# Transformer blocks: softmax attention, convolutional feed-forward, gated linear attention, MLP

A Trainium2 kernel in Tile, and a series of changes to it. Each change is traced through the code, then its result is given.

In the projections each float32 operand is split into a rounded `F32R` high part and a low remainder, and `mm3` adds three matmuls for one product; `hi` and `lo` hold the split activations in eight chunks of 128 features. In the attention phase `merge` interleaves Python generators: `modulation`, the attention stream `attn`, and `projections`, which emits `v_proj` for every second pair of heads and `qk_proj` for the next pair. `stage_qk` forms scores and probabilities in `P` tiles, `stage_t` transposes them in granules, `stage_pv` multiplies by `V`, and `stage_y` writes the sum of the result's two halves into `ytile[p]`. Finished pairs below 6 go to `ydram`, and `split_y` later puts every pair's output into `hi` and `lo`, replacing the input. Dependencies between tiles and the limited slots of each tag order the engines, following the order in which the generators emit the code.

## The inputs

The reference program's inputs, by name, type and shape:

~~~text
x: float32 [1, 1024, 1024]
w_in: float32 [1, 1024, 3080]
b_forget: float32 [1, 8]
rel_bias: float32 [1, 8, 257]
w_out: float32 [1, 1024, 1024]
ln1_g: float32 [1, 1024]
ln1_b: float32 [1, 1024]
w_up: float32 [1, 1024, 5632]
conv_w: float32 [1, 3, 5632]
conv_b: float32 [1, 5632]
w_down: float32 [1, 2816, 1024]
ln2_g: float32 [1, 1024]
ln2_b: float32 [1, 1024]
c_2: float32 [1, 1024]
ctx_2: float32 [1, 256, 1024]
c_ctx_2: float32 [1024]
ada_w_2: float32 [1, 1024, 6144]
ada_b_2: float32 [1, 6144]
norm1_g_2: float32 [1, 1024]
norm2_g_2: float32 [1, 1024]
mlp_w1_2: float32 [1, 1024, 4096]
mlp_w2_2: float32 [1, 4096, 1024]
gla_w_in_2: float32 [1, 1024, 3072]
gla_w_a1_2: float32 [1, 2, 1024, 16]
gla_w_a2_2: float32 [1, 2, 16, 512]
gla_b_a_2: float32 [1, 2, 512]
gla_g_head_2: float32 [1, 4, 256]
gla_w_o_2: float32 [1, 1024, 1024]
mlstm_w_up_2: float32 [0, 1024, 4096]
mlstm_conv_w_2: float32 [0, 4, 2048]
mlstm_conv_b_2: float32 [0, 2048]
mlstm_w_qkv_2: float32 [0, 3, 512, 4, 4]
mlstm_w_gate_2: float32 [0, 2, 6144, 8]
mlstm_b_gate_2: float32 [0, 2, 8]
mlstm_g_norm_2: float32 [0, 4, 512]
mlstm_skip_2: float32 [0, 2048]
mlstm_w_down_2: float32 [0, 2048, 1024]
pool_w_2: float32 [0, 4, 256, 256]
pool_b_2: float32 [0, 4, 256]
pool_scale_2: float32 [0, 1024]
final_g_2: float32 [1024]
~~~

## The kernel

This version passes the check below. Parts that the changes do not touch are left out, as marked.

~~~python
from collections import deque
from contextlib import ExitStack
import numpy as np
import concourse.bass as bass
import concourse.tile as tile
from concourse import mybir
from concourse.masks import make_identity
F32 = mybir.dt.float32
F32R = mybir.dt.float32r
BF16 = mybir.dt.bfloat16
AF = mybir.ActivationFunctionType
ALU = mybir.AluOpType
PSUM = bass.MemoryType.PSUM
P = 128
D = 1024
T = 1024
NT = T // P
KD = D // P
BIG = 3.0e38
LN_EPS = 1e-5
EPS = 1e-6
ALPHA = 2.0 ** 0.25
DFF = 2816
NCH = DFF // P
NMLP = 4096 // P
LAG = 1
AHEAD = 3
CTXSHARE = 60000
CTXL = 256
HV = 256
QSC = 128.0 ** -0.5
TAU = 16.0
def drain(gen):
    for _ in gen:
        pass
def merge(gens):
    live = [[g, float(total), 0.0] for g, total in gens]
    while live:
        s = min(live, key=lambda e: e[2] / e[1])
        try:
            s[2] += next(s[0]) or 1.0
        except StopIteration:
            live.remove(s)
def build(tc, I, out, dbg=None, stop=None):
    nc = tc.nc
    PE, ACT, DVE, POOL, SP = nc.tensor, nc.scalar, nc.vector, nc.gpsimd, nc.sync
    ctx = ExitStack()
    def pool(stack, name, bufs, **kw):
        return stack.enter_context(tc.tile_pool(name=name, bufs=bufs, **kw))
    const = pool(ctx, "const", 1)
    actp = pool(ctx, "act", 1)
    rawp = pool(ctx, "wraw", 2)
    wp = pool(ctx, "wsplit", 2)
    banks = {}
    def set_banks(st, n, plan):
        banks.clear()
        for tag, (width, bufs, uses) in plan.items():
            pl = pool(st, f"ps{n}{tag}", bufs, space=PSUM)
            for u in uses.split():
                banks[u] = (pl, tag, 512 * width)
    def acc(use, n=512):
        pl, tag, width = banks[use]
        return pl.tile([P, width], F32, tag=tag, name=use)[:, 0:n]
    ident = const.tile([P, P], F32, name="ident")
    ones = const.tile([P, 1], F32, name="ones")
    mhalf = const.tile([P, 1], F32, name="mhalf")
    POOL.memset(mhalf, -0.5)
    hi = actp.tile([P, KD, T], F32R, name="act_hi")
    lo = actp.tile([P, KD, T], F32R, name="act_lo")
    def split(raw, h, l, scale=None):
        if scale is None:
            ACT.copy(h, raw)
            DVE.tensor_tensor(out=l, in0=raw, in1=h, op=ALU.subtract)
        else:
            ACT.activation(h, raw, AF.Identity, scale=scale)
            DVE.scalar_tensor_tensor(out=l, in0=raw, scalar=scale, in1=h, op0=ALU.mult, op1=ALU.subtract)
    def wlist(name):
        a = I[name]
        n = int(np.prod(a.shape[:-2]))
        if len(a.shape) == 4:
            a = a.rearrange("a b p n -> (a b) p n")
        return [a[i] for i in range(n)]
    def w_get(ap):
        n = ap.shape[-1]
        r = rawp.tile([P, n], F32, tag="raw", name="raw")
        SP.dma_start(out=r, in_=ap)
        h = wp.tile([P, n], F32R, tag="wh", name="wh")
        l = wp.tile([P, n], F32R, tag="wl", name="wl")
        split(r, h, l)
        return h, l
    def mm3(o, ah, al, bh, bl, first, last):
        PE.matmul(out=o, lhsT=ah, rhs=bh, start=first, stop=False)
        PE.matmul(out=o, lhsT=ah, rhs=bl, start=False, stop=False)
        PE.matmul(out=o, lhsT=al, rhs=bh, start=False, stop=last)
    vec = {n: const.tile([P, 8], F32, name=f"v_{n}") for n in ("gs1", "sh1", "gsc", "shc", "gs2", "sh2")}
    ng = const.tile([P, 2, 8], F32, name="ng")
    adab = const.tile([P, 6, 8], F32, name="adab")
    ghead = const.tile([P, 8], F32, name="ghead")
    cs = const.tile([P, 16], F32, name="cs")
    convc = const.tile([P, 2 * NCH, 4], F32, name="convc")
    SP.dma_start(out=convc, in_=I["conv"])
    SP.dma_start(out=ng, in_=I["norms"])
    SP.dma_start(out=adab, in_=I["ada_b_p"])
    SP.dma_start(out=ghead, in_=I["ghead"])
    SP.dma_start(out=cs, in_=I["cs"])
    m2d = tc.dram_tile([P, D], F32, name="m2d")
    m5d = tc.dram_tile([P, D], F32, name="m5d")
    def ada(v, c0, n, ar, ac):
        accs = [ac.tile([P, n], F32, tag="acc", name="ada_acc")]
        if v < 2:
            accs.append(ac.tile([P, n], F32, tag="acc2", name="ada_acc2"))
        for k in range(KD):
            w = ar.tile([P, n], F32, tag="w", name="ada_w")
            SP.dma_start(out=w, in_=I["ada_w"][2 * v + c0 // 512, k][:, c0 % 512:c0 % 512 + n])
            for i, a in enumerate(accs):
                s = cs[:, 8 * i + k:8 * i + k + 1]
                if k == 0:
                    (POOL if v < 2 else DVE).tensor_scalar(out=a, in0=w, scalar1=s, scalar2=0.0, op0=ALU.mult, op1=ALU.add)
                elif v < 2:
                    x = ac.tile([P, n], F32, tag="prod", name="ada_prod", bufs=2)
                    POOL.tensor_scalar(out=x, in0=w, scalar1=s, scalar2=0.0, op0=ALU.mult, op1=ALU.add)
                    POOL.tensor_tensor(out=a, in0=a, in1=x, op=ALU.add)
                else:
                    DVE.scalar_tensor_tensor(out=a, in0=w, scalar=s, in1=a, op0=ALU.mult, op1=ALU.add)
            yield 1
        if v in (2, 5):
            psum = acc("ada", n)
            PE.matmul(out=psum, lhsT=ones.to_broadcast([P, P]), rhs=accs[0], start=True, stop=True)
            o = ac.tile([P, n], F32, tag="acc2", name="ada_o")
            cols = slice(c0, c0 + n)
            SP.dma_start(out=o, in_=I["ada_b"][v:v + 1, cols].to_broadcast([P, n]))
            DVE.tensor_tensor(out=o, in0=o, in1=psum, op=ALU.add)
            SP.dma_start(out=(m2d if v == 2 else m5d)[:, cols], in_=o)
        else:
            hs = slice(c0 // P, (c0 + n) // P)
            for i, a in enumerate(accs):
                psum = acc("ada", n // P)
                for j in range(n // P):
                    PE.matmul(out=psum[:, j:j + 1], lhsT=a[:, j * P:j * P + P], rhs=ones, start=True, stop=True)
                d = vec[{0: ("sh1", "shc"), 1: ("gs1", "gsc"), 3: ("sh2",), 4: ("gs2",)}[v][i]][:, hs]
                DVE.tensor_tensor(out=d, in0=psum, in1=adab[:, v, hs], op=ALU.add)
                if v in (1, 4):
                    DVE.scalar_tensor_tensor(out=d, in0=d, scalar=1.0, in1=ng[:, 0 if v == 1 else 1, hs], op0=ALU.add, op1=ALU.mult)
        yield 1
    ydram = [tc.dram_tile([P, T], F32, name=f"ydram{p}") for p in range(6)]
    def attention_phase():
        st = ExitStack()
        set_banks(st, "a", {"S": (1, 2, "S"), "tp": (1, 3, "ptp ada"), "mm": (1, 2, "proj"), "y": (1, 1, "y")})
        vp = pool(st, "vp", 1)
        qkp = pool(st, "qk", 2)
        pp = pool(st, "pp", 5)
        ptp = pool(st, "pt", 3)
        bp = pool(st, "bp", 2)
        yp = pool(st, "yp", 1)
        sm = pool(st, "sm", 4)
        f1 = pool(st, "f1", 1)
        ar = pool(st, "ar0", 2)
        Wqk, Wv = wlist("wqk"), wlist("wv")
        Wv0 = wlist("wv0")
        pair = {}
        V = [None] * NT
        def q_out(p, half, psum):
            X0, X1 = pair[p][:2]
            c = slice(half * 512, half * 512 + 512)
            a, b = slice(0, 64), slice(64, 128)
            ACT.activation(X0[a, c], psum[a], AF.Copy, scale=-0.125)
            ACT.activation(X1[b, c], psum[b], AF.Copy, scale=-0.125)
            DVE.scalar_tensor_tensor(out=X0[b, c], in0=psum[a], scalar=-0.125, in1=X0[a, c], op0=ALU.mult, op1=ALU.subtract)
            DVE.scalar_tensor_tensor(out=X1[a, c], in0=psum[b], scalar=-0.125, in1=X1[b, c], op0=ALU.mult, op1=ALU.subtract)
        def k_out(p, half, psum):
            Y0, Y1, Dk = pair[p][2:]
            c = slice(half * 512, half * 512 + 512)
            a, b = slice(0, 64), slice(64, 128)
            ACT.copy(Dk[:, c], psum)
            ACT.copy(Y0[b, c], psum[a])
            ACT.copy(Y1[a, c], psum[b])
            DVE.tensor_tensor(out=Y0[a, c], in0=psum[a], in1=Dk[a, c], op=ALU.subtract)
            DVE.tensor_tensor(out=Y1[b, c], in0=psum[b], in1=Dk[b, c], op=ALU.subtract)
        def alloc_pair(p):
            pair[p] = [qkp.tile([P, T], F32R, tag=n, name=n) for n in ("X0", "X1", "Y0", "Y1", "Dk")]
        def qk_proj(p):
            alloc_pair(p)
            for n, which in enumerate((q_out, k_out)):
                wh, wl = w_get(Wqk[2 * p + n])
                for half in range(2):
                    c = slice(half * 512, half * 512 + 512)
                    psum = acc("proj")
                    for k in range(KD):
                        kc = slice(k * P, k * P + P)
                        mm3(psum, wh[:, kc], wl[:, kc], hi[:, k, c], lo[:, k, c], k == 0, k == KD - 1)
                        if k % 2 == 1:
                            yield 1300
                    which(p, half, psum)
        zt = f1.tile([P, NT * 8], F32, name="zt")
        def v_proj(g):
            w2 = [w_get(Wv0[i] if g == 0 else Wv[2 * g - 2 + i]) for i in range(2)]
            n = 264 if g == 0 else 256
            for t in range(NT):
                tc_ = slice(t * P, t * P + P)
                psum = acc("proj", n)
                for k in range(KD):
                    wh, wl = w2[k // 4]
                    kc = slice((k % 4) * n, (k % 4) * n + n)
                    PE.matmul(out=psum, lhsT=hi[:, k, tc_], rhs=wh[:, kc], start=(k == 0), stop=False)
                    PE.matmul(out=psum, lhsT=hi[:, k, tc_], rhs=wl[:, kc], start=False, stop=False)
                    PE.matmul(out=psum, lhsT=lo[:, k, tc_], rhs=wh[:, kc], start=False, stop=(k == KD - 1))
                v = vp.tile([P, 4, 2, 64], F32R, tag=f"v{t}", name=f"v{t}")
                V[t] = v
                pv = psum[:, 0:256].rearrange("p (h d) -> p h d", h=4)
                ACT.copy(v[:, :, 0, :], pv)
                DVE.tensor_tensor(out=v[:, :, 1, :], in0=pv, in1=v[:, :, 0, :], op=ALU.subtract)
                if g == 0:
                    ACT.copy(zt[:, t * 8:t * 8 + 8], psum[:, 256:264])
                yield 2600
        alloc_pair(0)
        (qh, ql), (kh, kl) = w_get(Wqk[0]), w_get(Wqk[1])
        pq, pk = [acc("proj") for _ in range(2)], [acc("ptp") for _ in range(2)]
        for k in range(KD):
            r = pp.tile([P, T], F32, tag="P", name="xraw")
            SP.dma_start(out=r, in_=I["xT"][k])
            split(r, hi[:, k, :], lo[:, k, :])
            kc = slice(k * P, k * P + P)
            for half in range(2):
                c = slice(half * 512, half * 512 + 512)
                mm3(pq[half], qh[:, kc], ql[:, kc], hi[:, k, c], lo[:, k, c], k == 0, k == KD - 1)
                mm3(pk[half], kh[:, kc], kl[:, kc], hi[:, k, c], lo[:, k, c], k == 0, k == KD - 1)
        identb = f1.tile([P, P], BF16, name="identb")
        maskb = f1.tile([P, P], BF16, name="maskb")
        make_identity(nc, ident)
        DVE.tensor_copy(out=identb, in_=ident)
        POOL.memset(maskb, 0.0)
        POOL.affine_select(out=maskb, in_=maskb, pattern=[[-1, P]], compare_op=ALU.is_ge, fill=BIG, base=0, channel_multiplier=1)
        POOL.memset(ones, 1.0)
        sel8 = f1.tile([64, 8], F32R, name="sel8")
        selt = f1.tile([64, 8], F32, name="selt")
# ... lines 236 to 238 left out
        bf = f1.tile([8, 1], F32, name="bf")
# ... lines 240 to 243 left out
        cums = f1.tile([64, T], F32R, name="cums")
        def forget_sums():
            fa = pp.tile([P, T], F32, tag="P", name="fa")[0:8]
            fb = pp.tile([P, T], F32, tag="P", name="fb")[0:8]
            POOL.memset(cums.bitcast(F32), 0.0)
            for half in range(2):
                c = slice(half * 512, half * 512 + 512)
                zps = acc("S")
                for t in range(4):
                    tt = 4 * half + t
                    PE.transpose(out=zps[0:8, t * P:t * P + P], in_=zt[:, tt * 8:tt * 8 + 8], identity=ident)
                z8 = zps[0:8, :]
                ACT.activation(fa[:, c], z8, AF.Abs, bias=bf)
                DVE.tensor_scalar(out=fb[:, c], in0=z8, scalar1=bf, scalar2=0.0, op0=ALU.add, op1=ALU.min)
            ACT.activation(fa, fa, AF.Exp, scale=-1.0)
            ACT.activation(fa, fa, AF.Ln, bias=1.0)
            DVE.tensor_tensor(out=fb, in0=fb, in1=fa, op=ALU.subtract)
            DVE.tensor_tensor_scan(out=fa, data0=ones[0:8].to_broadcast([8, T]), data1=fb, initial=0.0, op0=ALU.mult, op1=ALU.add)
            ACT.copy(cums[0:8], fa)
            DVE.tensor_tensor(out=cums[32:40], in0=fa, in1=cums[0:8], op=ALU.subtract)
        bias = {}
        def make_bias(h):
            bt = bp.tile([P, T], F32, tag="bias", name="bias")
            if h >= 8:
                for half in range(2):
                    c = slice(half * 512, half * 512 + 512)
                    psum = acc("S")
                    PE.matmul(out=psum, lhsT=sel8[:, h - 8:h - 7].to_broadcast([64, P]), rhs=cums[:, c], start=True, stop=True)
                    ACT.copy(bt[:, c], psum)
            else:
                SP.dma_start(out=bt[:, 0:640], in_=I["relb"][h])
                POOL.tensor_scalar(out=bt[:, 0:640], in0=bt[:, 0:640], scalar1=-1.0, scalar2=None, op0=ALU.mult)
                POOL.memset(bt[0:64, 576:640], BIG)
                POOL.memset(bt[64:128, 0:64], BIG)
            bias[h] = bt
        ytile = {}
        Pt = {}
        yacc = {}
        def keys(h, t):
            return 0 if h >= 8 else max(0, t - 4)
        def stage_qk(h, j, i):
            t = 2 * j + i
            X0, X1, Y0, Y1, Dk = pair[h // 2]
            X, Y = (X0, Y0) if h % 2 == 0 else (X1, Y1)
            rows = slice(0, 64) if h % 2 == 0 else slice(64, 128)
            k0 = keys(h, t)
            W = (t + 1 - k0) * P
            tq = slice(t * P, t * P + P)
            Pm = pp.tile([P, T], F32, tag="P", name="P")
            mx = sm.tile([P, 4], F32, tag="mx", name="mx", bufs=8)
            b0 = 0 if h >= 8 else 640 - W
            cuts = [0, W] if W <= 512 else [0, P * ((W // P + 1) // 2), W]
            for n, (c0, c1) in enumerate(zip(cuts, cuts[1:])):
                S = acc("S", c1 - c0)
                kc = slice(k0 * P + c0, k0 * P + c1)
                PE.matmul(out=S, lhsT=X[:, tq], rhs=Y[:, kc], start=True, stop=False)
                diag = h >= 8 and c1 == W
                PE.matmul(out=S, lhsT=X[rows, tq], rhs=Dk[rows, kc], start=False, stop=not diag)
                if diag:
                    PE.matmul(out=S[:, c1 - c0 - P:c1 - c0], lhsT=identb, rhs=maskb, start=False, stop=True)
                DVE.tensor_tensor_reduce(out=Pm[:, c0:c1], in0=S, in1=bias[h][:, b0 + c0:b0 + c1], scale=1.0,
                                         scalar=BIG if n == 0 else mx[:, 3:4], op0=ALU.add, op1=ALU.min,
                                         accum_out=mx[:, 0:1] if c1 == W else mx[:, 3:4])
            ACT.activation(Pm[:, 0:W], Pm[:, 0:W], AF.Exp, bias=mx[:, 0:1], scale=-1.0, accum_out=mx[:, 1:2])
            DVE.reciprocal(out=mx[:, 2:3], in_=mx[:, 1:2])
            POOL.tensor_scalar(out=Pm[:, 0:W], in0=Pm[:, 0:W], scalar1=mx[:, 2:3], scalar2=0.0, op0=ALU.mult, op1=ALU.add)
            Pt[h, t] = Pm
        def items(h, j):
            t0, t1 = 2 * j, 2 * j + 1
            a0, a1 = keys(h, t0), keys(h, t1)
            full = [kb for kb in range(min(a0, a1), t1 + 1) if a0 <= kb <= t0 and a1 <= kb <= t1]
            part = [(kb, 0) for kb in range(a0, t0 + 1) if kb not in full]
            part += [(kb, 1) for kb in range(a1, t1 + 1) if kb not in full]
            grans, cur, used = [], [], 0
            for kb, qs in [(kb, (0, 1)) for kb in full] + [(kb, (i,)) for kb, i in part]:
                n = P * len(qs)
                if used + n > 512:
                    grans.append((cur, used))
                    cur, used = [], 0
                cur.append((kb, qs, used))
                used += n
            grans.append((cur, used))
            return grans
        def stage_t(h, j, gran):
            cur, used = gran
            tp = acc("ptp")
            for kb, qs, off in cur:
                for n, i in enumerate(qs):
                    t = 2 * j + i
                    kk = (kb - keys(h, t)) * P
                    PE.transpose(out=tp[:, off + n * P:off + n * P + P], in_=Pt[h, t][:, kk:kk + P], identity=ident)
            ph = ptp.tile([P, 512], F32R, tag="ph", name="ph")
            pl = ptp.tile([P, 512], F32R, tag="pl", name="pl")
            ACT.copy(ph[:, 0:used], tp[:, 0:used])
            DVE.tensor_tensor(out=pl[:, 0:used], in0=tp[:, 0:used], in1=ph[:, 0:used], op=ALU.subtract)
            return ph, pl
        def stage_pv(h, j, gran, pt, first, last):
            if first:
                yacc[h, j] = acc("y", 256)
            yps = yacc[h, j]
            cur, used = gran
            for n, (kb, qs, off) in enumerate(cur):
                lhsT = V[kb][:, h % 4].rearrange("p a d -> p (a d)")
                w = P * len(qs)
                o = yps[:, qs[0] * P:qs[0] * P + w]
                for m, part in enumerate(pt):
                    PE.matmul(out=o, lhsT=lhsT, rhs=part[:, off:off + w], start=(first and n == 0 and m == 0),
                              stop=(last and n == len(cur) - 1 and m == 1))
        def stage_y(h, j):
            yps = yacc.pop((h, j))
            p = h // 2
            if p not in ytile:
                ytile[p] = yp.tile([P, T], F32, tag="y", name="y")
            tmp = sm.tile([64, 256], F32, tag="ytmp", name="ytmp", bufs=2)
            ACT.copy(tmp, yps[64:128])
            r = (h % 2) * 64
            DVE.tensor_tensor(out=ytile[p][r:r + 64, j * 256:j * 256 + 256], in0=yps[0:64], in1=tmp, op=ALU.add)
            if h % 2 == 1 and j == 3:
                if p < 6:
                    SP.dma_start(out=ydram[p], in_=ytile[p])
                elif p == 6 and stop != "attn":
                    split_y(6)
        vdone = [0]
        feed = [iter(())]
        def need_v(n):
            while vdone[0] < n:
                next(feed[0])
        pend = deque()
        pvdone = [0]
        def pv_next():
            cur, g, pt, first, last = pend.popleft()
            need_v(8 * (cur[0] // 4) + 2 * cur[1] + 2)
            stage_pv(*cur, g, pt, first, last)
            if last:
                stage_y(*cur)
                pvdone[0] += 1
        units = [(h, j) for h in range(16) for j in range(4)]
        issued = [0]
        def ahead(n):
            while issued[0] < min(n, 2 * len(units)):
                (h, j), i = units[issued[0] // 2], issued[0] % 2
                if i == 0 and j == 0:
                    if h % 2 == 0 and h:
                        yield -1
                    make_bias(h)
                stage_qk(h, j, i)
                issued[0] += 1
                yield 75 * (2 * j + 1)
        def attn():
            for n, cur in enumerate(units):
                yield from ahead(2 * n + AHEAD + 1)
                grans = items(*cur)
                for gi, g in enumerate(grans):
                    pt = stage_t(*cur, g)
                    pend.append((cur, g, pt, gi == 0, gi == len(grans) - 1))
                    if gi == 0:
                        yield from ahead(2 * n + AHEAD + 2)
                    yield 450
                    if len(pend) > LAG:
                        pv_next()
                    yield 450
            while pend:
                pv_next()
                yield 450
        def attn_cost(p):
            return sum(900 * len(items(h, j)) + 150 * (2 * j + 1) for h in (2 * p, 2 * p + 1) for j in range(4)) + 450 * LAG
        stream = attn()
        def until_pair():
            for c in stream:
                if c < 0:
                    return
                yield c
        def projections(p):
            if p % 2 == 0:
                while pvdone[0] < 8 * p:
                    yield 300
                for c in v_proj(p // 2):
                    vdone[0] += 1
                    yield c
                if p == 0:
                    forget_sums()
            if p < 7:
                yield from qk_proj(p + 1)
        def modulation():
            ACT.activation(cs, cs, AF.Silu)
            for v in range(2):
                for c in range(0, D, 256):
                    yield from ada(v, c, 256, ar, f1)
        mod = modulation()
        def some(gen, n):
            for _ in range(n):
                try:
                    yield next(gen)
                except StopIteration:
                    return
        def split_y(p):
            if p < 6:
                y = pp.tile([P, T], F32, tag="P", name="yl")
                SP.dma_start(out=y, in_=ydram[p])
            else:
                y = ytile[p]
            kk = (p + 4) % 8
            split(y, hi[:, kk, :], lo[:, kk, :])
        for p in range(8):
            feed[0] = projections(p)
            merge([(some(mod, 13), 13), (until_pair(), attn_cost(p)), (feed[0], 20801 * ((p % 2 == 0) + (p < 7)) + 1)])
        if stop != "attn":
            for p in (0, 1, 2, 3, 4, 5, 7):
                split_y(p)
        return st, ytile
    st, ytile = attention_phase()
    if stop == "attn":
        for p in range(6):
            r = rawp.tile([P, T], F32, tag="raw", name="raw")
            SP.dma_start(out=r, in_=ydram[p])
            SP.dma_start(out=dbg["y"][(p + 4) % 8], in_=r)
        for p in (6, 7):
            SP.dma_start(out=dbg["y"][(p + 4) % 8], in_=ytile[p])
        st.close()
        ctx.close()
# ... lines 464 to 466 left out
    res = [resp.tile([P, D], F32, name=f"res{t}") for t in range(NT)]
# ... lines 468 to 471 left out
    def toks(t):
        return slice(t * P, t * P + P)
    def rstd_of(v, eps, scale=1.0):
        t = small.tile([P, 2], F32, tag="rstd", name="rstd")
        DVE.tensor_scalar(out=t[:, 0:1], in0=v, scalar1=scale, scalar2=eps, op0=ALU.mult, op1=ALU.add)
        POOL.tensor_tensor(out=t[:, 1:2], in0=t[:, 0:1], in1=mhalf, op=ALU.pow)
        return t[:, 1:2]
    def sums():
        return small.tile([P, 6], F32, tag="mv", name="mv")
    def layer_norm(r, mv, g, b, junk):
        DVE.tensor_scalar(out=mv[:, 2:3], in0=mv[:, 0:1], scalar1=mv[:, 1:2], scalar2=-1.0 / D, op0=ALU.add, op1=ALU.mult)
        ACT.activation(junk, r, AF.Square, bias=mv[:, 2:3], accum_out=mv[:, 3:4])
        rs = rstd_of(mv[:, 3:4], LN_EPS, 1.0 / D)
        POOL.tensor_scalar(out=r, in0=r, scalar1=mv[:, 2:3], scalar2=rs, op0=ALU.add, op1=ALU.mult)
        DVE.tensor_tensor(out=r, in0=r, in1=g, op=ALU.mult)
        DVE.tensor_tensor(out=r, in0=r, in1=b, op=ALU.add)
    def add_sum(o, a, b, s):
        DVE.tensor_tensor_reduce(out=o, in0=a, in1=b, scale=1.0, scalar=0.0, op0=ALU.add, op1=ALU.add, accum_out=s)
    def rms_of(r, junk, eps=EPS, n=D):
        ss = small.tile([P, 1], F32, tag="ss", name="ss")
        ACT.activation(junk, r, AF.Square, accum_out=ss)
        return rstd_of(ss, eps, 1.0 / n)
    def transposed(src, t, hi_t=None, lo_t=None, full=None, scale=None, shift=None, use="xtp"):
        hi_t = hi if hi_t is None else hi_t
        lo_t = lo if lo_t is None else lo_t
        for b in range(2):
            tp = acc(use)
            for j in range(4):
                k = 4 * b + j
                PE.transpose(out=tp[:, j * P:j * P + P], in_=src[:, k * P:k * P + P], identity=ident)
            o = tp.rearrange("p (k t) -> p k t", k=4)
            if full is not None:
                for j in range(4):
                    k = 4 * b + j
                    ACT.activation(full[:, k, :], tp[:, j * P:j * P + P], AF.Identity, bias=shift[:, k:k + 1], scale=scale[:, k:k + 1])
                o = full[:, 4 * b:4 * b + 4, :]
            h = hi_t[:, 4 * b:4 * b + 4, toks(t)]
            if full is None:
                ACT.copy(h, o)
            else:
                POOL.tensor_scalar(out=h, in0=o, scalar1=1.0, scalar2=0.0, op0=ALU.mult, op1=ALU.add)
            DVE.tensor_tensor(out=lo_t[:, 4 * b:4 * b + 4, toks(t)], in0=o, in1=h, op=ALU.subtract)
    def bcast(dst, name, row=0):
        a = I[name]
        SP.dma_start(out=dst, in_=a[row:row + 1, :].to_broadcast([P, D]))
    def square_product(wname, done, scale=None, st=None):
        wo = pool(st, "wo", 8)
        W = I[wname]
        for half in range(2):
            ws = []
            for k in range(KD):
                r = rawp.tile([P, 512], F32, tag="raw", name="raw")
                SP.dma_start(out=r, in_=W[k, half])
                h = wo.tile([P, 512], F32R, tag="h", name="woh")
                l = wo.tile([P, 512], F32R, tag="l", name="wol")
# ... lines 527 to 538 left out
    def gate_weights():
        nonlocal a2s, ba
        a2s = gc.tile([96, 2, 512], F32R, name="a2s")
        ba = gc.tile([P, 8], F32, name="ba")
        SP.dma_start(out=ba, in_=I["b_a"])
        r2 = rawp.tile([96, 2, 512], F32, tag="raw", name="a2raw")
        for i in range(3):
            SP.dma_start(out=r2[32 * i:32 * i + 32], in_=I["a2"])
        ACT.copy(a2s, r2)
        DVE.tensor_tensor(out=a2s[32:64], in0=r2[32:64], in1=a2s[32:64], op=ALU.subtract)
    def low_rank(hs, ht, c0, n):
        c = slice(c0, c0 + n)
        psum = acc("hps", n)[0:32]
        for t in range(n // P):
            PE.transpose(out=psum[:, toks(t)], in_=ht[c0 // P + t], identity=ident)
        ACT.copy(hs[0:32, c], psum)
        ACT.copy(hs[32:64, c], psum)
        DVE.tensor_tensor(out=hs[64:96, c], in0=psum, in1=hs[0:32, c], op=ALU.subtract)
    def gates(hs, h, c0, n, e, with_q):
# ... lines 558 to 560 left out
        for d in range(2):
# ... lines 562 to 564 left out
            t1 = gt.tile([P, n], F32, tag="t1", name="t1")
            t2 = gt.tile([P, n], F32, tag="t2", name="t2")
# ... lines 567 to 572 left out
        for d, (t1, t2) in enumerate(t12):
# ... lines 574 to 583 left out
            if with_q:
                q = ge.tile([P, n], F32, tag="q", name="eq")
                ACT.activation(q, t1, AF.Exp, scale=1.0 / TAU)
                eq.append(q)
            k = ge.tile([P, n], F32, tag="k", name="ek")
# ... lines 589 to 591 left out
    def tile_factors(e, nt):
        for d in range(2):
            if d == 0:
                DVE.tensor_tensor(out=e[d][:, 2, 0:nt - 1], in0=e[d][:, 0, 1:nt], in1=e[d][:, 1, 0:nt - 1], op=ALU.mult)
            else:
                DVE.tensor_tensor(out=e[d][:, 2, 1:nt], in0=e[d][:, 0, 1:nt], in1=e[d][:, 1, 0:nt - 1], op=ALU.mult)
    def decays():
        return [gs.tile([P, 4, NT], F32, tag=f"e{d}", name="e") for d in range(2)]
    def feature_product(w, ah, al, N):
        wh, wl = w_get(w)
        for c0 in range(0, N, 512):
            c = slice(c0, min(N, c0 + 512))
            psum = acc("fp", c.stop - c0)
            for k in range(KD):
                kc = slice(k * P, k * P + P)
                mm3(psum, wh[:, kc], wl[:, kc], ah[:, k, c], al[:, k, c], k == 0, k == KD - 1)
            yield c0 // 512, psum
    def token_product(w2, ah, al, nt, n=HV):
        w2 = [w_get(w) for w in w2]
        for t in range(nt):
            psum = acc("tokp", n)
            for k in range(KD):
                wh, wl = w2[k // 4]
                kc = slice((k % 4) * n, (k % 4) * n + n)
                PE.matmul(out=psum, lhsT=ah[:, k, toks(t)], rhs=wh[:, kc], start=(k == 0), stop=False)
                PE.matmul(out=psum, lhsT=ah[:, k, toks(t)], rhs=wl[:, kc], start=False, stop=False)
                PE.matmul(out=psum, lhsT=al[:, k, toks(t)], rhs=wh[:, kc], start=False, stop=(k == KD - 1))
            yield t, psum
    def k_tokens(kt):
        tp = acc("ktp", P)
        PE.transpose(out=tp, in_=kt, identity=ident)
        k = gs.tile([P, P], F32, tag="ktok", name="ktok")
        ACT.copy(k, tp)
        return k
    def state_sum(kt, v):
        k = k_tokens(kt)
        psum = acc("dS", HV)
        PE.matmul(out=psum, lhsT=k, rhs=v, start=True, stop=True)
        return psum
    def order(d, nt):
        return list(range(nt)) if d == 0 else list(range(nt - 1, -1, -1))
    def context(st):
# ... lines 634 to 637 left out
        ch = gc.tile([P, KD, CTXL], F32R, name="ctx_h")
        cl = gc.tile([P, KD, CTXL], F32R, name="ctx_l")
        hs = gc.tile([96, CTXL], F32R, name="ctx_hs")
# ... lines 641 to 647 left out
        ht = [gc.tile([P, 32], F32, name=f"ctx_ht{t}") for t in range(2)]
        for h in range(4):
            v = []
            def values():
                for t, psum in token_product(Wgv[2 * h:2 * h + 2] if h else Wgv0, ch, cl, 2, HV if h else HV + 32):
                    v.append(gv.tile([P, HV], F32, tag="v", name="vctx"))
                    ACT.copy(v[t], psum[:, 0:HV])
                    if h == 0:
                        ACT.copy(ht[t], psum[:, HV:HV + 32])
                    yield 2600
# ... lines 658 to 670 left out
            for d in range(2):
                a, b = order(d, 2)
                s = gS.tile([P, HV], F32, tag="S", name="S0")
# ... lines 674 to 682 left out
    def mixed():
# ... lines 684 to 687 left out
        g, b = aux.tile([P, D], F32, name="ln1g"), aux.tile([P, D], F32, name="ln1b")
        bcast(g, "ln1_g")
        bcast(b, "ln1_b")
        junk = aux.tile([P, D], BF16, name="junk")
        mv = {}
        def done(t, half, psum):
            c = slice(half * 512, half * 512 + 512)
            x = aux2.tile([P, 512], F32, tag="x", name="xres")
            SP.dma_start(out=x, in_=I["x"][toks(t), c])
            POOL.tensor_scalar(out=x, in0=x, scalar1=ALPHA, scalar2=0.0, op0=ALU.mult, op1=ALU.add)
            if half == 0:
                mv[t] = aux.tile([P, 6], F32, name=f"mv{t}")
            add_sum(res[t][:, c], psum, x, mv[t][:, half:half + 1])
            if half == 1:
                layer_norm(res[t], mv[t], g, b, junk)
                transposed(res[t], t)
# ... lines 704 to 706 left out
    def dump_res(key):
        for t in range(NT):
            SP.dma_start(out=dbg[key][toks(t), :], in_=res[t])
        ctx.close()
    if stop == "x1":
        return dump_res("x1")
    def up(w, name):
        wh, wl = w_get(w)
        psum = acc("up", T)
        for half in range(2):
            c = slice(half * 512, half * 512 + 512)
            for k in range(KD):
                kc = slice(k * P, k * P + P)
                mm3(psum[:, c], wh[:, kc], wl[:, kc], hi[:, k, c], lo[:, k, c], k == 0, k == KD - 1)
        return psum
    def down(chs, g, wds, wdr, wdp, evac, tile_outer):
        def load(ch, half):
            r = wdr.tile([P, 512], F32, tag="r", name="wdraw")
            SP.dma_start(out=r, in_=wds[2 * ch + half])
            h = wdp.tile([P, 512], F32R, tag="h", name="wdh")
            l = wdp.tile([P, 512], F32R, tag="l", name="wdl")
            split(r, h, l)
            return h, l
        def one(t, half, ws):
            psum = acc("down")
            for n, ch in enumerate(chs):
                gh, gl = g[ch]
                mm3(psum, gh[:, toks(t)], gl[:, toks(t)], *ws[n], n == 0, n == len(chs) - 1)
            evac(t, half, psum)
# ... lines 736 to 747 left out
    def ffn():
# ... lines 749 to 759 left out
        def conv(psum, i, tag):
            o = cp.tile([P, T], F32, tag=tag, name="conv")
            c = convc[:, i, :]
            ACT.activation(o, psum, AF.Identity, scale=c[:, 2:3], bias=c[:, 3:4])
            DVE.scalar_tensor_tensor(out=o[:, 1:T], in0=psum[:, 0:T - 1], scalar=c[:, 1:2], in1=o[:, 1:T], op0=ALU.mult, op1=ALU.add)
            DVE.scalar_tensor_tensor(out=o[:, 2:T], in0=psum[:, 0:T - 2], scalar=c[:, 0:1], in1=o[:, 2:T], op0=ALU.mult, op1=ALU.add)
            return o
        def evac(n):
            def f(t, half, psum):
                r = res[t][:, half * 512:half * 512 + 512]
                if n == 0:
                    DVE.scalar_tensor_tensor(out=r, in0=r, scalar=ALPHA, in1=psum, op0=ALU.mult, op1=ALU.add)
                elif n < len(groups) - 1:
                    DVE.tensor_tensor(out=r, in0=r, in1=psum, op=ALU.add)
                else:
                    if half == 0:
                        mv[t] = sums()
                    add_sum(r, psum, r, mv[t][:, half:half + 1])
                    if half == 1:
                        norm2(t)
# ... lines 780 to 783 left out
        def norm2(t):
            if not gb:
                gb.extend(gp.tile([P, D], F32, tag=c, name=f"ln2{c}") for c in ("gh", "gl"))
                bcast(gb[0], "ln2_g")
                bcast(gb[1], "ln2_b")
                junk.append(wdr.tile([P, D], BF16, tag="r", name="junk"))
            layer_norm(res[t], mv[t], *gb, junk[0])
            if stop != "x2":
                SP.dma_start(out=x2d[t], in_=res[t])
        def norm1(t):
            xn = cp.tile([P, D], F32, tag="cg", name="xn")
            rs = rms_of(res[t], junk[0])
            POOL.tensor_scalar(out=xn, in0=res[t], scalar1=rs, scalar2=0.0, op0=ALU.mult, op1=ALU.add)
            full = cp.tile([P, KD, P], F32, tag="cv", name="full")
            transposed(xn, t, full=full, scale=vec["gs1"], shift=vec["sh1"])
        def first_values():
            for t, psum in token_product(Wgv0, hi, lo, NT, HV + 32):
                ACT.copy(v0[t], psum[:, 0:HV])
                ACT.copy(ht[t], psum[:, HV:HV + 32])
                yield
        def modulation():
            for v in range(2, 6):
                for c in range(0, D, 256):
                    yield from ada(v, c, 256, ar, ac)
        mod = modulation()
        def gated(ch):
            for _ in range(7):
                next(mod, None)
            cv = conv(up(Wu[2 * ch], "uv"), 2 * ch, "cv")
            cg = conv(up(Wu[2 * ch + 1], "ug"), 2 * ch + 1, "cg")
            ACT.activation(cg, cg, AF.Gelu_apprx_tanh)
            DVE.tensor_tensor(out=cv, in0=cv, in1=cg, op=ALU.mult)
            return cv
        def halved(cv):
            o = gp.tile([P, T], F32R, tag="gh", name="gh"), gp.tile([P, T], F32R, tag="gl", name="gl")
            split(cv, *o)
            return o
        prev = iter(())
        for n, chs in enumerate(groups):
            last = n == len(groups) - 1
            g = {ch: halved(gated(ch)) for ch in (chs[:1] if last else chs)}
            if last:
                wait = {ch: gated(ch) for ch in chs[1:]}
                drain(prev)
                g.update({ch: halved(cv) for ch, cv in wait.items()})
            prev = down(chs, g, Wd, wdr, wdp, evac(n), last)
            if not last:
# ... lines 831 to 854 left out
    mask2 = gc.tile([P, 2, P], F32, name="mask2")
# ... lines 856 to 858 left out
    hs = gc.tile([96, T], F32R, name="hs")
    head = {}
    def prepare(h):
        G = [([], [], e) for e in decays()]
# ... lines 863 to 878 left out
        for t, psum in token_product(Wgv[2 * h:2 * h + 2], hi, lo, NT) if h else ():
            v.append(gv.tile([P, HV], F32, tag="v", name="v"))
            ACT.copy(v[t], psum)
        head[h] = G, v
    def tile_of(parts, t):
        return parts[t // 4][:, toks(t % 4)]
    def scan(h):
        G, v = head.pop(h)
        S0 = []
        for d in range(2):
            s = gS.tile([P, HV], F32, tag="Sf" if d == 0 else "S", name="Sin", bufs=2 if d == 0 else None)
# ... lines 890 to 894 left out
        def step(d, t, s, tag):
            f = G[d][2][:, 2, t:t + 1]
            n = gS.tile([P, HV], F32, tag=tag, name="Snew", bufs=2 if d == 0 else None)
            ACT.activation(n, s, AF.Identity, scale=f)
            psum = state_sum(tile_of(G[d][1], t), v[t])
            DVE.scalar_tensor_tensor(out=n, in0=psum, scalar=f, in1=n, op0=ALU.mult, op1=ALU.add)
            return n
# ... lines 902 to 905 left out
        for t in range(NT):
# ... lines 907 to 909 left out
            am = gs.tile([P, 2, P], F32, tag="am", name="am")
            DVE.tensor_tensor(out=am, in0=att.rearrange("p (d t) -> p d t", d=2), in1=mask2, op=ALU.mult)
            asum = gs.tile([P, P], F32, tag="asum", name="asum")
# ... lines 913 to 919 left out
            ss = small.tile([P, 1], F32, tag="ss", name="oss")
# ... lines 921 to 924 left out
    def gate_out(h):
        for t, psum in token_product(Wgr[2 * h:2 * h + 2], hi, lo, NT):
            s = gs.tile([P, HV], F32, tag="sil", name="sil")
            ACT.activation(s, psum, AF.Silu)
            dst = res[t][:, h * HV:h * HV + HV]
            DVE.tensor_tensor(out=dst, in0=dst, in1=s, op=ALU.mult)
# ... lines 931 to 938 left out
    def o_projection():
# ... lines 940 to 945 left out
        m = aux.tile([P, D], F32, name="m2b")
        SP.dma_start(out=m, in_=m2d)
        def done(t, half, psum):
            c = slice(half * 512, half * 512 + 512)
            r = res[t]
            x = aux2.tile([P, 512], F32, tag="x", name="x2res")
# ... lines 952 to 954 left out
            if half == 1:
                SP.dma_start(out=hd[t], in_=r)
                xn = aux2.tile([P, D], F32, tag="xn", name="xn2")
                full = aux2.tile([P, KD, P], F32, tag="full", name="full2")
# ... lines 959 to 966 left out
    def mlp():
# ... lines 968 to 976 left out
        m5 = fc.tile([P, D], F32, name="m5b")
        SP.dma_start(out=m5, in_=m5d)
        fg = fc.tile([P, D], F32, name="fg")
        bcast(fg, "final_g")
        def evac(n):
            def f(t, half, psum):
# ... lines 983 to 988 left out
                if n == len(groups) - 1 and half == 1:
                    r = res[t]
                    h = rp.tile([P, D], F32, tag="r", name="hres")
# ... lines 992 to 998 left out
        for n, chs in enumerate(groups):
            g = {}
            for ch in chs:
                r = rp.tile([P, T], F32, tag="r", name="relu")
                ACT.activation(r, up(W1[ch], "u"), AF.Relu)
                ACT.activation(r, r, AF.Square)
                g[ch] = gp.tile([P, T], F32R, tag="gh", name="gh"), gp.tile([P, T], F32R, tag="gl", name="gl")
# ... lines 1006 to 1010 left out
def tiles_of(w, cols):
    a = w[:, cols]
    n = a.shape[1]
    return np.ascontiguousarray(a.reshape(KD, P, n).transpose(1, 0, 2).reshape(P, KD * n))
def halves(w, cols):
    a = w[:, cols]
    n = a.shape[1]
    return np.ascontiguousarray(a.reshape(2, 4, P, n).transpose(0, 2, 1, 3).reshape(2, P, 4 * n))
def by_part(v):
    return np.ascontiguousarray(v.reshape(8, P).T)
def cut(w):
    return np.ascontiguousarray(w.reshape(-1, P, 2, 512).transpose(0, 2, 1, 3))
# ... lines 1023 to 1071 left out
def kernel(**inputs):
# ... lines 1073 to 1077 left out
    for name, a in layout(inputs).items():
        a = np.ascontiguousarray(a)
        arrays[f"in_{name}"] = a
        aps[name] = nc.dram_tensor(f"in_{name}", a.shape, mybir.dt.from_np(a.dtype), kind="ExternalInput").ap()
    out = nc.dram_tensor("out_0", (T, D), F32, kind="ExternalOutput").ap()
# ... lines 1083 to 1087 left out
~~~

## The check

Each version is built for the chip and then run in the instruction-level simulator with its race detector on. The run must end, and the outputs must be finite and agree with the reference within bounds. A version can fail by a data race (a PSUM bank conflict among them), a semaphore race, a deadlock, NaN or inf, wrong values, a read of memory that it has not written, or a refusal by the build. The simulator fills memory that was never written with NaN and refuses most reads of bytes that still belong to an earlier tile. Tile gives a tile its slot at its first write; tiles of one tag take their slots in the order in which the code first writes them, while other ready work may be reordered; a deadlock over slots is found when the kernel is built.

## Change 1, to the kernel above

~~~diff
--- before.py
+++ after.py
@@ -24,7 +24,7 @@
 NCH = DFF // P
 NMLP = 4096 // P
 LAG = 1
-AHEAD = 3
+AHEAD = 2
 CTXSHARE = 60000
 CTXL = 256
 HV = 256
@@ -358,16 +358,13 @@
             ACT.copy(tmp, yps[64:128])
             r = (h % 2) * 64
             DVE.tensor_tensor(out=ytile[p][r:r + 64, j * 256:j * 256 + 256], in0=yps[0:64], in1=tmp, op=ALU.add)
-            if h % 2 == 1 and j == 3:
-                if p < 6:
-                    SP.dma_start(out=ydram[p], in_=ytile[p])
-                elif p == 6 and stop != "attn":
-                    split_y(6)
+            if h % 2 == 1 and j == 3 and p < 6:
+                SP.dma_start(out=ydram[p], in_=ytile[p])
         vdone = [0]
-        feed = [iter(())]
+        vfeed = [iter(())]
         def need_v(n):
             while vdone[0] < n:
-                next(feed[0])
+                next(vfeed[0])
         pend = deque()
         pvdone = [0]
         def pv_next():
@@ -413,17 +410,15 @@
                 if c < 0:
                     return
                 yield c
-        def projections(p):
-            if p % 2 == 0:
-                while pvdone[0] < 8 * p:
-                    yield 300
-                for c in v_proj(p // 2):
-                    vdone[0] += 1
-                    yield c
-                if p == 0:
-                    forget_sums()
-            if p < 7:
-                yield from qk_proj(p + 1)
+        def values(p):
+            g = p // 2
+            while pvdone[0] < 16 * g:
+                yield 300
+            for c in v_proj(g):
+                vdone[0] += 1
+                yield c
+            if p == 0:
+                forget_sums()
         def modulation():
             ACT.activation(cs, cs, AF.Silu)
             for v in range(2):
@@ -445,8 +440,10 @@
             kk = (p + 4) % 8
             split(y, hi[:, kk, :], lo[:, kk, :])
         for p in range(8):
-            feed[0] = projections(p)
-            merge([(some(mod, 13), 13), (until_pair(), attn_cost(p)), (feed[0], 20801 * ((p % 2 == 0) + (p < 7)) + 1)])
+            vfeed[0] = values(p) if p % 2 == 0 else iter(())
+            merge([(some(mod, 13), 13), (until_pair(), attn_cost(p)), (vfeed[0], 20801), (qk_proj(p + 1) if p < 7 else iter(()), 20801)])
+            if p == 6 and stop != "attn":
+                split_y(6)
         if stop != "attn":
             for p in (0, 1, 2, 3, 4, 5, 7):
                 split_y(p)
~~~

The change sets `AHEAD` to 2, gives `merge` the value projection and `qk_proj` as separate generators, and moves `split_y(6)` from `stage_y` to after pair 6's `merge`. Two things are to be checked: whether every `wh`, `wl` and `proj` tile can get its slot when `v_proj` and `qk_proj` interleave, and whether `ytile[6]` is wholly written before `split_y(6)` reads it.

All four progress counts start at 0, so the first round of `merge` runs in list order. `values(0)` emits `w2`, which takes both `wh` slots of `wp`, and `v_proj`'s tile `t` 0. `qk_proj(1)` then calls `w_get`, which needs a third `wh`, and emits the first matmuls into its own `proj` tile. `v_proj`'s `t` 1 comes later in the code.

The third `wh` waits for a slot; `w2[0]` and `w2[1]` are both read until `t` 7. The `proj` tile of `t` 1 shares tag `mm` with `qk_proj`'s tile and must be first written after it, even if a bank is free. That first write is a matmul that reads the third `wh`. The circle is closed: two slots, three tiles, and `V[1]` never appears.

`AHEAD` 2 puts the `-1` at the start of unit 55, (13, 3), with the last granule of (13, 2) in `pend`. Rows 64 to 127, columns 512 to 1023, of `ytile[6]` are then unwritten when `split_y(6)` reads: a second fault, never reached because the deadlock stops the build.

Verdict: it deadlocks.

Result: the version deadlocked.

~~~text
DeadlockException: Deadlock detected!
Tile ada_acc_1103 (needed by I-1107, InstTensorScalarPtr from kernel.py::118) is waiting for a slot of tag 'acc' of pool 'f1' (bufs=1); all of that tag's slots are held by ada_acc_327.
Tile ada_acc2_1104 (needed by I-1108, InstTensorScalarPtr from kernel.py::118) is waiting for a slot of tag 'acc2' of pool 'f1' (bufs=1); all of that tag's slots are held by ada_acc2_328.
Tile ada_w_1203 (needed by I-1204, InstDMACopy from kernel.py::114) is waiting for a slot of tag 'w' of pool 'ar0' (bufs=2); all of that tag's slots are held by ada_w_1105, ada_w_1189.
Tile raw_1249 (needed by I-1250, InstDMACopy from kernel.py::86) is waiting for a slot of tag 'raw' (without tag= or offset=, a tile's tag is its name) of pool 'wraw' (bufs=2); all of that tag's slots are held by raw_393, raw_963.
[cut]
~~~

## Change 2, to the kernel above

~~~diff
--- before.py
+++ after.py
@@ -23,8 +23,7 @@
 DFF = 2816
 NCH = DFF // P
 NMLP = 4096 // P
-LAG = 1
-AHEAD = 3
+LAG = 2
 CTXSHARE = 60000
 CTXL = 256
 HV = 256
@@ -115,11 +114,7 @@
             for i, a in enumerate(accs):
                 s = cs[:, 8 * i + k:8 * i + k + 1]
                 if k == 0:
-                    (POOL if v < 2 else DVE).tensor_scalar(out=a, in0=w, scalar1=s, scalar2=0.0, op0=ALU.mult, op1=ALU.add)
-                elif v < 2:
-                    x = ac.tile([P, n], F32, tag="prod", name="ada_prod", bufs=2)
-                    POOL.tensor_scalar(out=x, in0=w, scalar1=s, scalar2=0.0, op0=ALU.mult, op1=ALU.add)
-                    POOL.tensor_tensor(out=a, in0=a, in1=x, op=ALU.add)
+                    DVE.tensor_scalar(out=a, in0=w, scalar1=s, scalar2=None, op0=ALU.mult)
                 else:
                     DVE.scalar_tensor_tensor(out=a, in0=w, scalar=s, in1=a, op0=ALU.mult, op1=ALU.add)
             yield 1
@@ -145,11 +140,11 @@
     ydram = [tc.dram_tile([P, T], F32, name=f"ydram{p}") for p in range(6)]
     def attention_phase():
         st = ExitStack()
-        set_banks(st, "a", {"S": (1, 2, "S"), "tp": (1, 3, "ptp ada"), "mm": (1, 2, "proj"), "y": (1, 1, "y")})
+        set_banks(st, "a", {"S": (1, 3, "S"), "tp": (1, 2, "ptp ada"), "mm": (1, 2, "proj"), "y": (1, 1, "y")})
         vp = pool(st, "vp", 1)
         qkp = pool(st, "qk", 2)
-        pp = pool(st, "pp", 5)
-        ptp = pool(st, "pt", 3)
+        pp = pool(st, "pp", 4)
+        ptp = pool(st, "pt", 4)
         bp = pool(st, "bp", 2)
         yp = pool(st, "yp", 1)
         sm = pool(st, "sm", 4)
@@ -172,8 +167,8 @@
             c = slice(half * 512, half * 512 + 512)
             a, b = slice(0, 64), slice(64, 128)
             ACT.copy(Dk[:, c], psum)
-            ACT.copy(Y0[b, c], psum[a])
-            ACT.copy(Y1[a, c], psum[b])
+            DVE.tensor_copy(out=Y0[b, c], in_=Dk[a, c])
+            DVE.tensor_copy(out=Y1[a, c], in_=Dk[b, c])
             DVE.tensor_tensor(out=Y0[a, c], in0=psum[a], in1=Dk[a, c], op=ALU.subtract)
             DVE.tensor_tensor(out=Y1[b, c], in0=psum[b], in1=Dk[b, c], op=ALU.subtract)
         def alloc_pair(p):
@@ -290,7 +285,7 @@
             W = (t + 1 - k0) * P
             tq = slice(t * P, t * P + P)
             Pm = pp.tile([P, T], F32, tag="P", name="P")
-            mx = sm.tile([P, 4], F32, tag="mx", name="mx", bufs=8)
+            mx = sm.tile([P, 4], F32, tag="mx", name="mx")
             b0 = 0 if h >= 8 else 640 - W
             cuts = [0, W] if W <= 512 else [0, P * ((W // P + 1) // 2), W]
             for n, (c0, c1) in enumerate(zip(cuts, cuts[1:])):
@@ -358,65 +353,49 @@
             ACT.copy(tmp, yps[64:128])
             r = (h % 2) * 64
             DVE.tensor_tensor(out=ytile[p][r:r + 64, j * 256:j * 256 + 256], in0=yps[0:64], in1=tmp, op=ALU.add)
-            if h % 2 == 1 and j == 3:
-                if p < 6:
-                    SP.dma_start(out=ydram[p], in_=ytile[p])
-                elif p == 6 and stop != "attn":
-                    split_y(6)
+            if h % 2 == 1 and j == 3 and p < 6:
+                SP.dma_start(out=ydram[p], in_=ytile[p])
         vdone = [0]
         feed = [iter(())]
         def need_v(n):
             while vdone[0] < n:
                 next(feed[0])
         pend = deque()
-        pvdone = [0]
         def pv_next():
             cur, g, pt, first, last = pend.popleft()
             need_v(8 * (cur[0] // 4) + 2 * cur[1] + 2)
             stage_pv(*cur, g, pt, first, last)
             if last:
                 stage_y(*cur)
-                pvdone[0] += 1
-        units = [(h, j) for h in range(16) for j in range(4)]
-        issued = [0]
-        def ahead(n):
-            while issued[0] < min(n, 2 * len(units)):
-                (h, j), i = units[issued[0] // 2], issued[0] % 2
-                if i == 0 and j == 0:
-                    if h % 2 == 0 and h:
-                        yield -1
-                    make_bias(h)
-                stage_qk(h, j, i)
-                issued[0] += 1
-                yield 75 * (2 * j + 1)
-        def attn():
-            for n, cur in enumerate(units):
-                yield from ahead(2 * n + AHEAD + 1)
-                grans = items(*cur)
+        def attn(pairs):
+            units = [(h, j) for p in pairs for h in (2 * p, 2 * p + 1) for j in range(4)]
+            for n in range(len(units) + 1):
+                nxt = units[n] if n < len(units) else None
+                cur = units[n - 1] if n else None
+                grans = items(*cur) if cur else []
+                if nxt:
+                    if nxt[1] == 0:
+                        make_bias(nxt[0])
+                    stage_qk(nxt[0], nxt[1], 0)
+                    yield 150 * (2 * nxt[1] + 1)
                 for gi, g in enumerate(grans):
                     pt = stage_t(*cur, g)
                     pend.append((cur, g, pt, gi == 0, gi == len(grans) - 1))
-                    if gi == 0:
-                        yield from ahead(2 * n + AHEAD + 2)
+                    if gi == 0 and nxt:
+                        stage_qk(nxt[0], nxt[1], 1)
                     yield 450
                     if len(pend) > LAG:
                         pv_next()
                     yield 450
+                if not cur and nxt:
+                    stage_qk(nxt[0], nxt[1], 1)
             while pend:
                 pv_next()
                 yield 450
         def attn_cost(p):
             return sum(900 * len(items(h, j)) + 150 * (2 * j + 1) for h in (2 * p, 2 * p + 1) for j in range(4)) + 450 * LAG
-        stream = attn()
-        def until_pair():
-            for c in stream:
-                if c < 0:
-                    return
-                yield c
         def projections(p):
             if p % 2 == 0:
-                while pvdone[0] < 8 * p:
-                    yield 300
                 for c in v_proj(p // 2):
                     vdone[0] += 1
                     yield c
@@ -446,7 +425,9 @@
             split(y, hi[:, kk, :], lo[:, kk, :])
         for p in range(8):
             feed[0] = projections(p)
-            merge([(some(mod, 13), 13), (until_pair(), attn_cost(p)), (feed[0], 20801 * ((p % 2 == 0) + (p < 7)) + 1)])
+            merge([(some(mod, 13), 13), (attn([p]), attn_cost(p)), (feed[0], 20800 * ((p % 2 == 0) + (p < 7)) + 1)])
+            if p == 6 and stop != "attn":
+                split_y(6)
         if stop != "attn":
             for p in (0, 1, 2, 3, 4, 5, 7):
                 split_y(p)
~~~

The change runs attention pair by pair with `LAG` 2, resizes several pools, moves work to `DVE`, drops the `pvdone` wait and moves `split_y(6)`. Two things are to be checked: whether four `P` slots serve the live `Pt` tiles together with `fa` and `fb`, and whether each `merge` returns with `pend` empty, so that `ytile[6]` is complete and old `V` tiles are read.

Each trip of `attn` but the first and the last issues `stage_qk` for the next unit's first tile, then the granules of `cur`, with the second tile after granule 0. Two tiles of `cur` and two of `nxt` make four live `P` tiles, and the fifth is first written one trip later, after every transpose of `cur`. `fa` and `fb` can fall between granules. They then wait for the remaining transposes of `cur`, which use `tp` banks, `ph`, `pl` and `V` but no new `P` tile; `v_proj(0)` precedes `forget_sums`, which has no yield and reads no later `P` tile. Four slots suffice.

`merge` drops a generator only at `StopIteration`, and `attn([p])` ends with `while pend:`. After pair 6, `stage_y` has written 2 · 4 blocks of 64 by 256, all of `ytile[6]`, before pair 7 asks for `yp`'s one slot. `v_proj(3)` and `qk_proj(7)` are emitted too, so `split_y(6)` overwrites nothing still to be projected. Old `V` tiles are read by `stage_pv` calls emitted before the next `v_proj`, and each `v{t}` slot waits for these reads.

Verdict: it passes the check.

Result: the version passed the check.

## Change 3, to the kernel above

~~~diff
--- before.py
+++ after.py
@@ -24,7 +24,7 @@
 NCH = DFF // P
 NMLP = 4096 // P
 LAG = 1
-AHEAD = 3
+AHEAD = 2
 CTXSHARE = 60000
 CTXL = 256
 HV = 256
~~~

The change lowers `AHEAD` from 3 to 2, so `attn` issues `stage_qk` one query tile less far ahead of the transposes. Two things are to be checked: whether both `Pt` tiles of a unit are issued before `stage_t` reads them, and whether the shifted pair boundary in `until_pair` still leaves `split_y(6)` after the last projection that reads `hi` and `lo`.

At the start of unit n, `ahead(2 * n + AHEAD + 1)` now issues query tiles until the count is 2n + 3, or all 128 are issued. Unit n owns tiles 2n and 2n + 1, so both are entered in `Pt` before `stage_t` indexes `Pt[h, t]`, and tile 2n + 2 is issued as well. After granule 0 the count rises to 2n + 4. Tile 2n + 4 is issued only at unit n + 1, after all transposes of unit n, so four `P` tiles of `stage_qk` are live in five slots, one fewer than before the change. This place holds.

The `-1` stands before tile 112. Unit 54 allows 111 and then 112 tiles, and unit 55 allows 113 at its start, so `until_pair` of pair 6 returns before (13, 3) is transposed. The `merge` of pair 6 still exhausts `projections(6)`, with `v_proj(3)` and `qk_proj(7)`, the last readers of the input in `hi` and `lo`. `stage_y` for (13, 3) is emitted in pair 7's `merge`, where `projections(7)` emits nothing. Its `split_y(6)` follows the write of the last block of `ytile[6]`, so it reads complete data and overwrites a slice that no projection still needs.

Verdict: it passes the check.

Result: the version passed the check.

## Change 4, to the kernel above

~~~diff
--- before.py
+++ after.py
@@ -213,19 +213,38 @@
                     ACT.copy(zt[:, t * 8:t * 8 + 8], psum[:, 256:264])
                 yield 2600
         alloc_pair(0)
-        (qh, ql), (kh, kl) = w_get(Wqk[0]), w_get(Wqk[1])
         pq, pk = [acc("proj") for _ in range(2)], [acc("ptp") for _ in range(2)]
+        wqk = [[], []]
+        def weights(n, half):
+            r = rawp.tile([P, 512], F32, tag="raw", name="raw")
+            h, l = (vp.tile([P, 512], F32R, tag=f"v{4 * n + 2 * half + i}", name="w0") for i in range(2))
+            SP.dma_start(out=r, in_=Wqk[n][:, half * 512:half * 512 + 512])
+            split(r, h, l)
+            wqk[n].append((h, l))
+        weights(0, 0)
         for k in range(KD):
             r = pp.tile([P, T], F32, tag="P", name="xraw")
             SP.dma_start(out=r, in_=I["xT"][k])
-            split(r, hi[:, k, :], lo[:, k, :])
-            kc = slice(k * P, k * P + P)
+            if k == 0:
+                weights(1, 0)
+                for half in range(2):
+                    c = slice(half * 512, half * 512 + 512)
+                    split(r[:, c], hi[:, k, c], lo[:, k, c])
+            else:
+                split(r, hi[:, k, :], lo[:, k, :])
+            if k == 1:
+                weights(0, 1)
+                weights(1, 1)
+            (qh, ql), (kh, kl) = (w[k // 4] for w in wqk)
+            kc = slice(k % 4 * P, k % 4 * P + P)
             for half in range(2):
                 c = slice(half * 512, half * 512 + 512)
                 mm3(pq[half], qh[:, kc], ql[:, kc], hi[:, k, c], lo[:, k, c], k == 0, k == KD - 1)
                 mm3(pk[half], kh[:, kc], kl[:, kc], hi[:, k, c], lo[:, k, c], k == 0, k == KD - 1)
         identb = f1.tile([P, P], BF16, name="identb")
         maskb = f1.tile([P, P], BF16, name="maskb")
+        for t, n in ((cs, "cs"), (convc, "conv"), (ng, "norms"), (adab, "ada_b_p"), (ghead, "ghead")):
+            SP.dma_start(out=t, in_=I[n])
         make_identity(nc, ident)
         DVE.tensor_copy(out=identb, in_=ident)
         POOL.memset(maskb, 0.0)
~~~

The change loads the first query and key weights in halves into tiles under the `v0` to `v7` tags, splits the first input chunk in halves, and adds loads of five constants. Two things are to be checked: whether the `w0` tiles are fully read before `v_proj` writes tiles of the same tags, and whether the added load of `cs` precedes the `Silu` in `modulation`.

`tag=f"v{4 * n + 2 * half + i}"` gives the eight `w0` tiles the tags `v0` to `v7`, once each, with 512 elements per partition, the size of `[P, 4, 2, 64]`. Chunks 0 to 3 read half 0 and chunks 4 to 7 read half 1 through `w[k // 4]`, and `k % 4 * P` indexes within the half. Half 0 is loaded by `k` 0 and half 1 at `k` 1. All these matmuls are emitted before the first `merge`, where `v_proj` runs. Each tag has one slot, so a `V` tile waits for the reads of its `w0` tile, and these reads need no `V` tile. The reuse is ordered and has no circle.

The earlier `SP.dma_start(out=cs, in_=I["cs"])` remains, so the added loop writes the same bytes a second time. `modulation()` is a generator: its `ACT.activation(cs, cs, AF.Silu)` is emitted at the first `next`, inside the first `merge`, after the added loop. The write-after-write and read dependencies on `cs` put `Silu` last, so `ada` reads activated values. The four other constants receive identical bytes twice.

Verdict: it passes the check.

Result: the version passed the check.

## Change 5, to the kernel above

~~~diff
--- before.py
+++ after.py
@@ -358,11 +358,8 @@
             ACT.copy(tmp, yps[64:128])
             r = (h % 2) * 64
             DVE.tensor_tensor(out=ytile[p][r:r + 64, j * 256:j * 256 + 256], in0=yps[0:64], in1=tmp, op=ALU.add)
-            if h % 2 == 1 and j == 3:
-                if p < 6:
-                    SP.dma_start(out=ydram[p], in_=ytile[p])
-                elif p == 6 and stop != "attn":
-                    split_y(6)
+            if h % 2 == 1 and j == 3 and p < 6:
+                SP.dma_start(out=ydram[p], in_=ytile[p])
         vdone = [0]
         feed = [iter(())]
         def need_v(n):
~~~

The change removes the `split_y(6)` branch from `stage_y` and keeps the store of pairs below 6 to `ydram`. Two things are to be checked: whether `hi[:, 2, :]` and `lo[:, 2, :]` hold pair 6's output when the attention phase ends, and whether each `ydram[p]` is stored from a complete `ytile[p]` before `split_y` loads it.

Two lines of the kernel above fill slice 2 of `hi` and `lo` in this phase: `split(r, hi[:, k, :], lo[:, k, :])` at `k` 2, and `split_y(6)`, since `kk = (p + 4) % 8` is 2. The closing loop is `for p in (0, 1, 2, 3, 4, 5, 7):`, which fills slices 4, 5, 6, 7, 0, 1 and 3. With the branch gone, no call of `split_y(6)` is left. `ytile[6]` is not stored either, because `ydram` has six tiles and the store asks for `p < 6`, and `yp`'s single slot passes to `ytile[7]`. The phase ends with slice 2 holding the split of `I["xT"][2]`.

The store of `ydram[p]` stands after the `DVE.tensor_tensor` of head 2p + 1, `j` 3, the eighth block of 64 by 256, so it reads a complete tile. `split_y` loads it after the last `merge`. This place holds.

The output of heads 12 and 13, 128 of 1024 features, reaches no later line of the full run, and input values stand in its place. All bytes are written and finite, so the result is wrong values.

Verdict: it gives wrong values.

Result: the version gave wrong values.

~~~text
output 0 (1, 1024, 1024): relative error 4.241e-01 (under 2e-2 is asked for); farthest at (0, 688, 597): -78.8551254272461 for -29.22608757019043
~~~

## Change 6, on top of change 3

~~~diff
--- before.py
+++ after.py
@@ -24,7 +24,7 @@
 NCH = DFF // P
 NMLP = 4096 // P
 LAG = 1
-AHEAD = 2
+AHEAD = 4
 CTXSHARE = 60000
 CTXL = 256
 HV = 256
@@ -290,7 +290,7 @@
             W = (t + 1 - k0) * P
             tq = slice(t * P, t * P + P)
             Pm = pp.tile([P, T], F32, tag="P", name="P")
-            mx = sm.tile([P, 4], F32, tag="mx", name="mx", bufs=8)
+            mx = sm.tile([P, 4], F32, tag="mx", name="mx")
             b0 = 0 if h >= 8 else 640 - W
             cuts = [0, W] if W <= 512 else [0, P * ((W // P + 1) // 2), W]
             for n, (c0, c1) in enumerate(zip(cuts, cuts[1:])):
@@ -358,16 +358,13 @@
             ACT.copy(tmp, yps[64:128])
             r = (h % 2) * 64
             DVE.tensor_tensor(out=ytile[p][r:r + 64, j * 256:j * 256 + 256], in0=yps[0:64], in1=tmp, op=ALU.add)
-            if h % 2 == 1 and j == 3:
-                if p < 6:
-                    SP.dma_start(out=ydram[p], in_=ytile[p])
-                elif p == 6 and stop != "attn":
-                    split_y(6)
+            if h % 2 == 1 and j == 3 and p < 6:
+                SP.dma_start(out=ydram[p], in_=ytile[p])
         vdone = [0]
-        feed = [iter(())]
+        vfeed = [iter(())]
         def need_v(n):
             while vdone[0] < n:
-                next(feed[0])
+                next(vfeed[0])
         pend = deque()
         pvdone = [0]
         def pv_next():
@@ -413,17 +410,15 @@
                 if c < 0:
                     return
                 yield c
-        def projections(p):
-            if p % 2 == 0:
-                while pvdone[0] < 8 * p:
-                    yield 300
-                for c in v_proj(p // 2):
-                    vdone[0] += 1
-                    yield c
-                if p == 0:
-                    forget_sums()
-            if p < 7:
-                yield from qk_proj(p + 1)
+        def values(p):
+            g = p // 2
+            while pvdone[0] < 16 * g:
+                yield 300
+            for c in v_proj(g):
+                vdone[0] += 1
+                yield c
+            if p == 0:
+                forget_sums()
         def modulation():
             ACT.activation(cs, cs, AF.Silu)
             for v in range(2):
@@ -445,8 +440,10 @@
             kk = (p + 4) % 8
             split(y, hi[:, kk, :], lo[:, kk, :])
         for p in range(8):
-            feed[0] = projections(p)
-            merge([(some(mod, 13), 13), (until_pair(), attn_cost(p)), (feed[0], 20801 * ((p % 2 == 0) + (p < 7)) + 1)])
+            vfeed[0] = values(p) if p % 2 == 0 else iter(())
+            merge([(some(mod, 13), 13), (until_pair(), attn_cost(p)), (vfeed[0], 20801), (qk_proj(p + 1) if p < 7 else iter(()), 20801)])
+            if p == 6 and stop != "attn":
+                split_y(6)
         if stop != "attn":
             for p in (0, 1, 2, 3, 4, 5, 7):
                 split_y(p)
~~~

The change sets `AHEAD` to 4, gives `mx` the pool's four buffers, merges the value projection and `qk_proj` as separate generators, and moves `split_y(6)` after pair 6's `merge`. Two things are to be checked: whether `wh`, `wl`, `proj` and `P` tiles can always get their slots in first-write order, and whether `ytile[6]` is wholly written before `split_y(6)` reads it.

In the first round of `merge`, `values(0)` takes both `wh` slots for `w2` and emits `t` 0; `qk_proj(1)` follows with a third `wh` and the first matmul into its `proj` tile; `v_proj`'s `t` 1 is emitted later. The third `wh` waits until `w2` is released, after `t` 7. The `proj` tile of `t` 1 must be first written after `qk_proj`'s tile of the same tag `mm`, whose first matmul reads the third `wh`. Each waits for the other, and `V[1]` is never made.

With `AHEAD` 4, `ahead(2 * n + AHEAD + 2)` puts a sixth `P` tile against five slots. It waits for remaining transposes, which write no `P` tile; their `ph` slots are freed by `stage_pv`, which needs `V`. So `P` closes no circle alone but stalls behind the first.

The `-1` now comes at the start of unit 54, (13, 2), with the last granule of (13, 1) in `pend`. `split_y(6)` would read rows 64 to 127, columns 256 to 1023, of `ytile[6]` unwritten. That second fault is not reached, because the deadlock is found during the build.

Verdict: it deadlocks.

Result: the version deadlocked.

~~~text
DeadlockException: Deadlock detected!
Tile ada_acc_1111 (needed by I-1115, InstTensorScalarPtr from kernel.py::118) is waiting for a slot of tag 'acc' of pool 'f1' (bufs=1); all of that tag's slots are held by ada_acc_327.
Tile ada_acc2_1112 (needed by I-1116, InstTensorScalarPtr from kernel.py::118) is waiting for a slot of tag 'acc2' of pool 'f1' (bufs=1); all of that tag's slots are held by ada_acc2_328.
Tile ada_w_1162 (needed by I-1163, InstDMACopy from kernel.py::114) is waiting for a slot of tag 'w' of pool 'ar0' (bufs=2); all of that tag's slots are held by ada_w_1113, ada_w_1148.
Tile raw_1208 (needed by I-1209, InstDMACopy from kernel.py::86) is waiting for a slot of tag 'raw' (without tag= or offset=, a tile's tag is its name) of pool 'wraw' (bufs=2); all of that tag's slots are held by raw_393, raw_972.
[cut]
~~~
